# A change to a kernel

A Trainium2 kernel in raw Bass. Each change is traced through the code before it is run; then its result is given, and at the end why.

## The inputs

From the reference program:

~~~python
D_MODEL = 1024
BATCH = 1
SEQ = 1024
DEPTH = 2
DEC_BATCH = 8
DEC_SEQ = 1
PAST_LEN = 2048
PAGE_SIZE = 128
N_MEM = 256
MEM_HEADS = 4
MEM_HD = D_MODEL // MEM_HEADS
FOX_HEADS = 8
FOX_HD = 64
FOX_WIDTH = FOX_HEADS * FOX_HD
Q_BLOCK = 128
POOL_WINDOWS = (2, 4, 8, 16)
POOL_GROUPS = len(POOL_WINDOWS)
POOL_WIDTH = D_MODEL // 2
POOL_GC = POOL_WIDTH // POOL_GROUPS
POOL_BUF = max(POOL_WINDOWS) - 1
SSM_HEADS = 16
SSM_HD = 64
SSM_INNER = SSM_HEADS * SSM_HD
SSM_GROUPS = 2
SSM_STATE = 128
CONV_W = 4
SSM_CHUNK = 128
CONV_CH = SSM_INNER + 2 * SSM_GROUPS * SSM_STATE
GMLP_WIDTH = D_MODEL // 2
GMLP_GROUPS = 4
GMLP_GC = GMLP_WIDTH // GMLP_GROUPS
GMLP_CHUNK = 128
D_FF = -(-8 * D_MODEL // (3 * 256)) * 256
ALPHA = (2 * DEPTH) ** 0.25
BETA = (8 * DEPTH) ** -0.25
LN_EPS = 1e-5
N_AB = (DEPTH + 1) // 2
N_CD = DEPTH // 2
AB_IN = 3 * FOX_WIDTH + FOX_HEADS + POOL_WIDTH
AB_OUT = FOX_WIDTH + POOL_WIDTH
CD_IN = SSM_INNER + CONV_CH + SSM_HEADS + 2 * GMLP_WIDTH
~~~

The reference program's inputs, by name, type and shape:

~~~text
x_prompt: float32 [1, 1024, 1024]
x_sample: float32 [8, 1, 1024]
cache_fox_k: float32 [1, 160, 128, 8, 64]
cache_fox_v: float32 [1, 160, 128, 8, 64]
cache_fox_logf: float32 [1, 160, 128, 8]
state_pool: float32 [1, 8, 15, 512]
state_conv: float32 [1, 8, 3, 1536]
state_ssm: float32 [1, 8, 16, 64, 128]
cache_mem_k: float32 [2, 8, 256, 4, 256]
cache_mem_v: float32 [2, 8, 256, 4, 256]
page_table: int32 [8, 16]
mem_prompt: float32 [1, 256, 1024]
w_in_ab: float32 [1, 1024, 2056]
b_forget: float32 [1, 8]
w_pool: float32 [1, 4, 128, 128]
pool_scale: float32 [1, 512]
w_out_ab: float32 [1, 1024, 1024]
w_in_cd: float32 [1, 1024, 3600]
conv_w: float32 [1, 4, 1536]
conv_b: float32 [1, 1536]
dt_bias: float32 [1, 16]
a_log: float32 [1, 16]
d_skip: float32 [1, 16]
ssm_norm_w: float32 [1, 1024]
gmlp_ln_g: float32 [1, 512]
gmlp_ln_b: float32 [1, 512]
w_spatial: float32 [1, 4, 128, 128]
b_spatial: float32 [1, 4, 128]
w_out_cd: float32 [1, 1536, 1024]
ln_mix_g: float32 [2, 1024]
ln_mix_b: float32 [2, 1024]
w_xq: float32 [2, 1024, 1024]
w_xk: float32 [2, 1024, 1024]
w_xv: float32 [2, 1024, 1024]
w_xo: float32 [2, 1024, 1024]
ln_x_g: float32 [2, 1024]
ln_x_b: float32 [2, 1024]
w_gate: float32 [2, 1024, 2816]
w_up: float32 [2, 1024, 2816]
w_down: float32 [2, 2816, 1024]
ln_ff_g: float32 [2, 1024]
ln_ff_b: float32 [2, 1024]
~~~

## The kernel

This version passes the check below. Parts that the changes do not touch are left out, as marked.

~~~python
from contextlib import ExitStack
import concourse.bass as bass
from concourse import mybir
F32 = mybir.dt.float32
F32R = mybir.dt.float32r
I32 = mybir.dt.int32
ALU = mybir.AluOpType
ACT = mybir.ActivationFunctionType
AX = mybir.AxisListType
RMAX = bass.bass_isa.ReduceOp.max
RADD = bass.bass_isa.ReduceOp.add
ds = bass.ds
P = 128
D = 1024
DC = D // P
SEQ = 1024
NT = SEQ // P
DECB = 8
# ... lines 19 to 24 left out
BIG = 1e30
FH, FD = 8, 64
FW = FH * FD
PAGE, NPG = 128, 16
NPHYS = 160
WINDOWS = (2, 4, 8, 16)
PBUF = 15
# ... lines 32 to 40 left out
def hybrid_step(nc, A, O):
    with ExitStack() as ctx:
        sems = {}
        def sem(name):
            if name not in sems:
                sems[name] = ctx.enter_context(nc.semaphore(name))
            return sems[name]
        def sb(name, shape, dt=F32, at=None):
            return (at or ctx).enter_context(nc.sbuf_tensor(name, shape, dt))
# ... lines 50 to 54 left out
        ident = sb("ident", [P, P])
# ... lines 56 to 63 left out
        nmax = sb("nmax", [P, 8])
        rsum = sb("rsum", [P, 8])
        rinv = sb("rinv", [P, 8])
        st_sum = sb("st_sum", [P, 4, DECB])
        page_idx = sb("page_idx", [1, DECB * NPG], I32)
        lf_new = sb("lf_new", [P, DECB * FH])
        sc_new = sb("sc_new", [1, DECB * FH])
        s_red = sb("s_red", [P, 4, DECB * FH])
# ... lines 72 to 74 left out
        s_new = sb("s_new", [P, 4, DECB])
        inv_cnt = sb("inv_cnt", [P, 4, 16])
        w_small = sb("w_small", [P, DC, SH])
        xs_area = ExitStack()
        xs = sb("xs", [P, 2, DC, TOK], F32R, xs_area)
        rest = ExitStack()
# ... lines 81 to 87 stand in the diff
        prow = sb("prow", [P, 2, P], F32, rest)
        rest.close()
        rest = ExitStack()
        sum_x = sb("sum_x", [P, TOK], F32, rest)
        sum_sq = sb("sum_sq", [P, TOK], F32, rest)
        sq = sb("sq", [P, TOK], F32, rest)
        ln_rest = ExitStack()
        hs = sb("hs", [P, 2, DC, TOK], F32R, ln_rest)
        ln_rest.close()
        ln_rest = ExitStack()
        qx = sb("qx", [P, DC, TOK], F32, ln_rest)
        mem_s = sb("mem_s", [P, 2, DC, NMEM], F32R, ln_rest)
        mkT = sb("mkT", [P, DC, NMEM], F32, ln_rest)
        mem_n = sb("mem_n", [P, 2, D], F32, ln_rest)
        ln_rest.close()
        rest.close()
        xs_area.close()
# ... lines 105 to 119 stand in the diff
        sc_area.close()
        xs_area.close()
        xs_area = ExitStack()
        rows = sb("rows", [FH, 5, TOK], F32, xs_area)
        lf_nat = sb("lf_nat", [P, NT + 1, FH], F32, xs_area)
        xs_area.close()
        xs_area = ExitStack()
        mkv = sb("mkv", [P, 4, 2, D], F32, xs_area)
        qbx = sb("qbx", [P, 2, D], F32, xs_area)
        probx = sb("probx", [P, 2, D], F32, xs_area)
        pTx = sb("pTx", [P, 2, 2 * MH, P], F32, xs_area)
        qn = sb("qn", [DECB, D], F32, xs_area)
        xs_area.close()
        rest = ExitStack()
        sb("beside_xs", [P, 2, DC, TOK], F32R, rest)
        xbc = sb("xbc", [P, 12, TOK], F32, rest)
        acc = sb("acc", [P, 2, TOK], F32, rest)
        work = sb("work", [P, 4, 1024], F32, rest)
        tail = sb("tail", [P, 12, CONVW - 1 + DECB], F32, rest)
        convT = sb("convT", [P, 12, DECB, CONVW - 1], F32, rest)
        dtn = sb("dtn", [P, 2, NT, SH], F32, rest)
        ends = sb("ends", [P, SH, NT], F32, rest)
        sdt = sb("sdt", [P, 2, DC, DECB], F32, rest)
        dec_end = sb("dec_end", [P, NT, SH], F32, rest)
        dec_chunk = sb("dec_chunk", [P, SH, NT], F32, rest)
        ys = sb("ys", [P, DC, DECB], F32, rest)
        rest.close()
        rest = ExitStack()
        sb("beside_xs_too", [P, 2, DC, TOK], F32R, rest)
        sb("under_yd", [P, DC, TOK], F32, rest)
        yd_s = sb("yd_s", [P, 2, 4, TOK], F32R, rest)
        rest.close()
        b_nat = work[:, 0:2].rearrange("p a (i n) -> p (a i) n", n=2 * SN)
        cbT = work[:, 2:4].rearrange("p g (i n) -> p g i n", n=P)
        xs_area = ExitStack()
        xdt = sb("xdt", [P, NT, SI], F32, xs_area)
        hprev = sb("hprev", [P, NT, SI], F32, xs_area)
        xs_area.close()
        xs_area = ExitStack()
        rows16 = sb("rows16", [SH, 6, TOK], F32, xs_area)
        ctail = sb("ctail", [CONVW - 1 + DECB, CCH], F32, xs_area)
        xs_area.close()
        xs_area = ExitStack()
        gv = sb("gv", [P, 4, TOK], F32, xs_area)
        gu = sb("gu", [P, 4, TOK], F32, xs_area)
        sst = sb("sst", [P, DECB, DC, SN], F32, xs_area)
        xs_area.close()
        ps = ctx.enter_context(nc.psum_tensor("ps", [P, 8, 512], F32))
        ps_set = [ps[:, 0:3, 0:TB], ps[:, 3:6, 0:TB]]
        lf_flat = lf_pg[:].rearrange("p b g h -> p (b g h)")
# ... lines 170 to 192 left out
        def loop(eng, n, body):
            if n == 1:
                body(0)
            else:
                with eng.Fori(0, n) as i:
                    body(i)
        def load_pair(sp, g, src0, src1, nk=DC, first=False):
# ... lines 200 to 238 left out
        COL = {"ln_mix_g": 0, "ln_mix_b": 16, "ln_x_g": 32, "ln_x_b": 48, "ln_ff_g": 64,
# ... lines 240 to 243 left out
        q_d = scratch("q_d", [DECB, FW])
        ks_d = scratch("ks_d", [DECB, FH])
        c_d = scratch("c_d", [FH, SEQ])
# ... lines 247 to 256 left out
        def sp_setup(sp):
            for n, name in enumerate(("ln_mix_g", "ln_mix_b", "ln_x_g", "ln_x_b", "ln_ff_g", "ln_ff_b",
                                      "pool_scale", "conv_b", "ssm_norm_w", "gmlp_ln_g", "gmlp_ln_b")):
                src = A[name].rearrange("a (c p) -> (a c) p", p=P)
                sp.dma_start(prow[COL[name]:COL[name] + src.shape[0], 0, :], src).then_inc(sem("rows_in"), 16)
            sp.dma_start(prow[0:48, 1, :], A["conv_w"].rearrange("a j (c p) -> (a j c) p", p=P)).then_inc(sem("rows_in"), 16)
            for n, (t0, m) in enumerate(tiles):
                if n >= 2:
                    sp.wait_ge(sem("xT_ready"), n - 1)
# ... lines 266 to 271 stand in the diff
            sp.dma_start(tiny[0:SH, 2:3], A["a_log"].rearrange("a h -> h a")).then_inc(sem("w_small_in"), 16)
        def pool_setup(pool):
            then = chain(pool, "pool_setup")
            then(pool.memset(ident[:], 0.0))
            then(pool.memset(future[:], 0.0))
            then(pool.memset(ones[:], 1.0))
# ... lines 278 to 286 left out
            pool.affine_select(out=ident[:], in_=ident[:], compare_op=ALU.not_equal, fill=1.0, base=0,
                               pattern=[[-1, P]], channel_multiplier=1).then_inc(sem("const_ready"), 1)
            pool.affine_select(out=future[:], in_=future[:], compare_op=ALU.is_ge, fill=BIG, base=0,
# ... lines 290 to 299 left out
        def pe_setup(pe):
            pe.wait_ge(sem("const_ready"), N_CONST)
            pe.wait_ge(sem("rows_in"), 16 * 12)
            pe.transpose(ps[:, 0, 0:P], prow[:, 0, :], ident[:])
            pe.transpose(ps[:, 0, P:P + 48], prow[0:48, 1, :], ident[0:48, 0:48]).then_inc(pe_steps, mark("colsT_ready"))
            for n, (t0, m) in enumerate(tiles):
# ... lines 306 to 308 left out
                for c in range(DC):
                    mm = pe.transpose(ps[:, 2 + 2 * (n % 2) + c // 4, m * (c % 4):m * (c % 4 + 1)],
                                      xin[0:m, n % 2, P * c:P * (c + 1)], ident[0:m, 0:m])
# ... lines 312 to 333 left out
        def sp_stream(sp, name, src, nk=DC, skip=0):
            g0, n = G0[name], G1[name] - G0[name]
            if skip < n:
                loop(sp, n - skip, lambda i: load_pair(sp, g0 + skip + i, *src(i + skip), nk=nk))
        def pe_stream(pe, name, act_in, nk=DC, n=NB, width=TB):
# ... lines 339 to 346 left out
            loop(pe, cnt, body)
        def act_stream(act, name, evac=None):
# ... lines 349 to 362 left out
            if g0 == 0:
                body(0, first=True)
                loop(act, cnt - 1, lambda i: body(i + 1))
            elif G1[name] == N_PAIRS:
                loop(act, cnt - 1, body)
                body(cnt - 1, last=True)
            else:
                loop(act, cnt, body)
        def dve_stream(dve, name, evac=None):
# ... lines 372 to 381 left out
            if G1[name] == N_PAIRS:
                loop(dve, cnt - 1, body)
                body(cnt - 1, last=True)
            else:
                loop(dve, cnt, body)
# ... lines 387 to 421 left out
        def act_gates(act):
# ... lines 423 to 428 left out
            act.activation(rows[:, 2, :], rows[:, 1, :], ACT.Ln, bias=1.0).then_inc(act_steps, mark("gate_ln"))
# ... lines 430 to 450 left out
        def act_gate_rows(act):
            act.wait_ge(pe_steps, step("lfT_ready"))
            act.copy(lf_nat[:, 0:NT], ps[:, 0, 0:FH * NT].rearrange("p (n h) -> p n h", h=FH)).then_inc(sem("lf_nat_ready"), 1)
            act.copy(lf_nat[0:DECB, NT], ps[0:DECB, 0, FH * NT:FH * (NT + 1)]).then_inc(sem("lf_nat_ready"), 1)
# ... lines 455 to 459 left out
        def sp_naturals(sp):
            sp.dma_start(w_pl[:], A["w_pool"][0].rearrange("g c e -> c g e")).then_inc(sem("w_pool_in"), 16)
            sp.dma_start(kst[0:DECB * PBUF, 0, :],
                         A["state_pool"][0].rearrange("b t c -> (b t) c")).then_inc(sem("w_pool_in"), 16)
            sp.dma_start(O["pool_state_sample"][0, :, 0:PBUF - 1, :], A["state_pool"][0, :, 1:PBUF, :]).then_inc(sem("stored"), 16)
        def pe_naturals(pe):
# ... lines 466 to 480 left out
            for c in range(4):
                mm = pe.transpose(ps[0:PBUF, 7, P * c:P * (c + 1)], proj[:, 12 + c, SEQ - PBUF:SEQ], ident[:])
# ... lines 483 to 485 left out
            for c in range(16):
                mm = pe.transpose(ps[0:DECB, 3 + c // 4, P * (c % 4):P * (c % 4 + 1)], proj[:, c, SEQ:TOK], ident[:])
            mm.then_inc(pe_steps, mark("s_natT_ready"))
        def act_naturals(act):
            for i in range(NT):
# ... lines 491 to 500 left out
                act.dma_start(O["fox_v_prompt"][0, 0, P * i:P * (i + 1)].rearrange("t h d -> t (h d)").rearrange("t (c n) -> t c n", c=4),
                              proj[:, 8:12, P * i:P * (i + 1)]).then_inc(sem("stored"), 16)
            act.wait_ge(pe_steps, step("ulastT_ready"))
            act.copy(ulast[:], ps[0:PBUF, 7, :]).then_inc(act_steps, mark("ulast_ready"))
            act.wait_ge(act_steps, step("ulast_ready"))
            act.dma_start(O["pool_state_prompt"][0, 0], ulast[:]).then_inc(sem("stored"), 16)
            act.wait_ge(pe_steps, step("s_natT_ready"))
            act.copy(s_nat[:], ps[0:DECB, 3:7, :]).then_inc(act_steps, mark("s_nat_ready"))
            act.wait_ge(act_steps, step("s_nat_ready"))
            act.dma_start(q_d, s_nat[:, 0]).then_inc(sem("q_stored"), 16)
            act.dma_start(O["fox_k_sample"][0, :, 0].rearrange("b h d -> b (h d)"), s_nat[:, 1]).then_inc(sem("stored"), 16)
            act.dma_start(O["fox_v_sample"][0, :, 0].rearrange("b h d -> b (h d)"), s_nat[:, 2]).then_inc(sem("stored"), 16)
            act.dma_start(O["pool_state_sample"][0, :, PBUF - 1, :], s_nat[:, 3]).then_inc(sem("stored"), 16)
# ... lines 514 to 518 left out
        def dve_new_scores(dve):
            then = chain(dve, "dve_new_chain")
            dve.wait_ge(act_steps, step("s_nat_ready"))
            then(dve.tensor_tensor(qk[0:DECB, 0, 0], s_nat[:, 0], s_nat[:, 1], ALU.mult))
            dve.tensor_reduce(tiny[0:DECB, 8:8 + FH], qk[0:DECB, 0, 0].rearrange("b (h d) -> b h d", h=FH),
                              AX.X, ALU.add).then_inc(dve_steps, mark("new_scores"))
        def dve_state_sums(dve):
            dve.wait_ge(pe_steps, step("stateT_ready"))
            st = ps[:, 7, 0:4 * DECB * PBUF].rearrange("p (g b t) -> p g b t", g=4, t=PBUF)
            for g, w in enumerate(WINDOWS):
                dve.tensor_reduce(st_sum[:, g], st[:, g, :, PBUF - (w - 1):PBUF], AX.X,
# ... lines 530 to 554 left out
        def pe_pool(pe):
            pe.wait_ge(sem("lf_nat_ready"), 2)
            pe.wait_ge(act_steps, step("s_nat_ready"))
            for g in range(4):
                pe.wait_ge(sem("pool_ready"), g + 1)
                if g >= 2:
                    pe.wait_ge(sem("pool_copied"), g - 1)
# ... lines 562 to 565 left out
        def act_pool(act):
            for g in range(4):
                act.wait_ge(sem("pool_products"), g + 1)
                act.activation(blocks(proj[:, 12 + g]), ps_set[g % 2], ACT.Copy,
                               scale=col("pool_scale", g)).then_inc(sem("pool_copied"), 1)
        N_ATT = FH * NT
        score_ps = [ps[:, 0:2, :].rearrange("p a n -> p (a n)"), ps[:, 2:4, :].rearrange("p a n -> p (a n)")]
        pT_ps = ps[:, 4:6, :].rearrange("p a (b n) -> p (a b) n", n=P)
        def head_rows(h):
            return slice(FD * (h % 2), FD * (h % 2 + 1))
        def act_load_c(act, h):
# ... lines 577 to 579 left out
            act.dma_start(cb[:, h % 2], c_d[h:h + 1, :].to_broadcast([P, SEQ])).then_inc(sem(f"row_loaded{h % 2}"), 16)
        def pool_mask(pool, h):
# ... lines 582 to 584 left out
            pool.tensor_tensor(cbd[:, h % 2], cb[:, h % 2].rearrange("p (i n) -> p i n", n=P),
                               future[:].unsqueeze(1).to_broadcast([P, NT, P]), ALU.add).then_inc(sem("masked"), 1)
        def pe_scores(pe, n):
# ... lines 588 to 591 left out
            for k0 in range(0, P * (i + 1), 512):
                k1 = min(k0 + 512, P * (i + 1))
                mm = pe.matmul(score_ps[n % 2][:, k0:k1], proj[r, h // 2, P * i:P * (i + 1)],
                               proj[r, 4 + h // 2, k0:k1], start=True, stop=True)
            mm.then_inc(sem("scores_ready"), 1)
        def dve_shift(dve, n):
            h, i = divmod(n, NT)
# ... lines 599 to 613 stand in the diff
                              negate=True).then_inc(sem("nmax_ready"), 1)
        def act_exp(act, n):
            k = P * (n % NT + 1)
# ... lines 617 to 636 stand in the diff
            act.wait_ge(sem("pT_ready"), n + 1)
            if n >= 2:
                act.wait_ge(sem("out_ready"), n - 1)
            act.copy(pT[:, n % 2, 0:j], pT_ps[:, 0:j]).then_inc(sem("pT_copied"), 1)
        def pe_values(pe, n):
            h, i = divmod(n, NT)
            pe.wait_ge(sem("pT_copied"), n + 1)
            if n:
                pe.wait_ge(sem("out_copied"), n)
            for j in range(i + 1):
                v0 = P * j + FD * (h % 2)
                mm = pe.matmul(ps[head_rows(h), 6, 0:P], proj[:, 8 + h // 2, v0:v0 + FD],
                               pT[:, n % 2, j], start=(j == 0), stop=(j == i))
            mm.then_inc(sem("out_ready"), 1)
        def act_out(act, n):
            h, i = divmod(n, NT)
            act.wait_ge(sem("out_ready"), n + 1)
            act.copy(proj[head_rows(h), h // 2, P * i:P * (i + 1)],
                     ps[head_rows(h), 6, 0:P]).then_inc(sem("out_copied"), 1)
        page_loaded = [sem("page_loaded0"), sem("page_loaded1")]
# ... lines 657 to 675 stand in the diff
                    sp.dma_start(kpage[:, slot, e], cache[0, ds(page(j + e), 1)].rearrange("a t h d -> (a t) (h d)")
                                 ).then_inc(page_loaded[slot], 16)
            def keys(b2):
                for r in range(2):
                    sp.wait_ge(page_free[0], 8 * b2 + 4 * r + 1)
                    sp.dma_start(qb[:, r], q_d[ds(2 * b2 + r, 1), :].to_broadcast([P, FW])).then_inc(sem(f"q_row_loaded{r}"), 16)
                    for s2 in range(NPG // 4):
                        for slot in range(2):
                            uh = 8 * b2 + 4 * r + s2
                            fill(slot, uh, 4 * uh + 2 * slot, A["cache_fox_k"])
            loop(sp, DECB // 2, keys)
            def values(uh):
                for slot in range(2):
                    fill(slot, N_STEP // 2 + uh, 4 * uh + 2 * slot, A["cache_fox_v"])
            loop(sp, N_STEP // 2, values)
        def pool_keys(pool, u):
            b, slot = u // (NPG // 2), u % 2
# ... lines 693 to 696 left out
            pool.tensor_tensor(qk[:, slot], kpage[:, slot], qb[:, b % 2].unsqueeze(1).to_broadcast([P, 2, FW]),
                               ALU.mult).then_inc(page_free[slot], 1)
        def dve_keys(dve, u):
            b, g, slot = u // (NPG // 2), 2 * (u % (NPG // 2)), u % 2
            dve.wait_ge(page_free[slot], u // 2 + 2)
            dve.tensor_reduce(sc[:, b, :, g:g + 2].rearrange("p h g -> p g h"),
                              qk[:, slot].rearrange("p g (h d) -> p g h d", h=FH), AX.X,
                              ALU.add).then_inc(sem("keys_reduced"), 1)
        def pe_suffix(pe, q):
            pe.wait_ge(sem("lf_loaded"), 16 * DECB * NPG)
            if q:
                pe.wait_ge(sem("suffix_copied"), 2 * q)
            src = lf_flat[:, 256 * q:256 * (q + 1)]
            pe.matmul(ps[:, 7, 0:256], later[:], src, start=True, stop=True)
            pe.matmul(ps[:, 7, 256:512], ones[:], src, start=True, stop=True).then_inc(sem("suffix_ready"), 1)
        def dve_suffix(dve, q):
# ... lines 713 to 717 left out
            dve.tensor_copy(lf_flat[:, 256 * q:256 * (q + 1)], ps[:, 7, 256:512]).then_inc(sem("suffix_copied"), 1)
        def dve_later_pages(dve):
# ... lines 720 to 722 left out
            for g in range(NPG - 2, -1, -1):
                then(dve.tensor_tensor(lf_pg[:, :, g], lf_pg[:, :, g], lf_pg[:, :, g + 1], ALU.add))
            sv = suf.rearrange("p (b g h) -> p b g h", b=DECB, h=FH)
            then(dve.tensor_tensor(sv[:, :, 0:NPG - 1], sv[:, :, 0:NPG - 1], lf_pg[:, :, 1:NPG], ALU.add))
            then(dve.tensor_tensor(sv, sv, lf_new[:].rearrange("p (b h) -> p b h", b=DECB).unsqueeze(2)
                                   .to_broadcast([P, DECB, NPG, FH]), ALU.add))
        def dve_sample_softmax(dve):
            then = chain(dve, "dve_softmax_chain")
            dve.wait_ge(sem("keys_reduced"), N_STEP)
            bh = "p (b h) -> p b h"
            past = sc[:, :, :, 0:NPG]
            sv = suf.rearrange("p (b g h) -> p b h g", b=DECB, h=FH)
            then(dve.tensor_tensor(past, past, sv, ALU.add))
            then(dve.tensor_copy(sc[0:1, :, :, NPG], sc_new[:].rearrange(bh, b=DECB)))
            dve.tensor_reduce(s_red[:, 0].rearrange(bh, b=DECB), sc[:], AX.X, ALU.max).then_inc(dve_steps, mark("s_max_ready"))
            dve.wait_ge(pool_steps, step("s_max_all"))
            dve.tensor_tensor(sc[:], sc[:], s_red[:, 1].rearrange(bh, b=DECB).unsqueeze(3)
                              .to_broadcast([P, DECB, FH, NPG + 1]), ALU.subtract).then_inc(dve_steps, mark("sc_shifted"))
# ... lines 741 to 744 left out
            dve.tensor_tensor(sc[:], sc[:], s_red[:, 3].rearrange(bh, b=DECB).unsqueeze(3)
                              .to_broadcast([P, DECB, FH, NPG + 1]), ALU.mult).then_inc(dve_steps, mark("sc_ready"))
# ... lines 747 to 751 left out
        def act_sample_softmax(act):
            act.wait_ge(dve_steps, step("sc_shifted"))
            act.activation(sc[:], sc[:], ACT.Exp).then_inc(act_steps, mark("sc_exp"))
        s_out = ps[:, 7, 0:64].rearrange("p (c b r) -> p c b r", c=4, r=2)
        def pe_sample_values(pe, u):
            b, slot = u // (NPG // 2), u % 2
            pe.wait_ge(page_loaded[slot], 32 * (N_STEP // 2 + u // 2 + 1))
            if u == 0:
                pe.wait_ge(dve_steps, step("sc_ready"))
                pe.wait_ge(sem("suffix_copied"), 8)
            for e in range(2):
                g = 2 * (u % (NPG // 2)) + e
                for c in range(4):
                    mm = pe.matmul(s_out[:, c, b], kpage[:, slot, e, P * c:P * (c + 1)], sc[:, b, 2 * c:2 * c + 2, g],
                                   start=(u == 0 and e == 0 and c == 0), stop=(u == N_STEP - 1 and e == 1 and c == 3),
                                   skip_group_check=True)
            mm.then_inc(page_free[slot], 1)
        def pe_sample_new(pe):
            pe.matmul(ps[:, 7, 128:192], ones[0:1, :], sc[0:1, :, :, NPG].rearrange("p b h -> p b h"),
                      start=True, stop=True).then_inc(pe_steps, mark("s_values_ready"))
        def dve_sample_out(dve):
            dve.wait_ge(pe_steps, step("s_values_ready"))
            p_new = ps[:, 7, 128:192].rearrange("p (b c r) -> p r c b", b=DECB, r=2)
            for r in range(2):
                rs = slice(FD * r, FD * (r + 1))
                ins = dve.tensor_tensor(s_new[rs], proj[rs, 8:12, SEQ:TOK], p_new[rs, r], ALU.mult)
            chain(dve, "dve_")(ins)
            for r in range(2):
                rs = slice(FD * r, FD * (r + 1))
# ... lines 781 to 786 stand in the diff
            pool.wait_ge(dve_steps, step("new_scores"))
            pool_mask(pool, 0)
            for n in range(N_ATT):
                if n % NT == 4 and n // NT + 1 < FH:
                    pool_mask(pool, n // NT + 1)
                if n < 32:
                    pool_keys(pool, 2 * n)
                    pool_keys(pool, 2 * n + 1)
                if n == 33:
                    pool_sample_softmax(pool)
        def pe_attention(pe):
            pe.wait_ge(sem("lf_nat_ready"), 2)
            pe.wait_ge(act_steps, step("s_nat_ready"))
            pe.wait_ge(sem("v_copied"), NT)
# ... lines 801 to 820 stand in the diff
            act.wait_ge(sem("pool_copied"), 4)
            act_load_c(act, 0)
            act_load_c(act, 1)
            for n in range(N_ATT + 2):
                if n < N_ATT:
# ... lines 826 to 835 stand in the diff
                if k == 0:
                    act.wait_ge(sem("s_att_ready"), 2)
                    act.wait_ge(sem("out_copied"), N_ATT)
                act.copy(xs[:, 0, k], proj[:, AB_CHUNKS[k]]).then_inc(sem("xs_hi"), 1)
        AB_CHUNKS = (0, 1, 2, 3, 12, 13, 14, 15)
        def dve_attention(dve):
            dve.wait_ge(sem("pool_copied"), 4)
            dve.memset(sc[:, :, :, NPG], -BIG).then_inc(dve_steps, mark("sc_cleared"))
            dve.wait_ge(dve_steps, step("sc_cleared"))
            for n in range(N_ATT + 1):
                if n < N_ATT:
# ... lines 847 to 880 left out
        def pool_sums(pool, name, ln):
# ... lines 882 to 902 left out
            loop(pool, cnt, body)
# ... lines 904 to 913 left out
        def act_norm_stats(act, ln):
# ... lines 915 to 917 left out
            act.activation(sum_sq[:], sum_sq[:], ACT.Sqrt, bias=eps[:, 0:1]).then_inc(sem("ln_act_step"), 1)
# ... lines 919 to 934 left out
        def act_norm_affine(act, ln, k):
            g = cols[:, ds(LN_G[ln] + k, 1)]
            b = cols[:, ds(LN_B[ln] + k, 1)]
            act.wait_ge(sem("ln_shifted"), DC * ln + k + 1)
            settle(act)
            act.activation(xs[:, 0, ds(k, 1)].rearrange("p a n -> p (a n)"), chunk(x, k), ACT.Identity, bias=b, scale=g)
            act.activation(chunk(x, k), chunk(x, k), ACT.Identity, bias=b, scale=g).then_inc(sem("ln_x"), 1)
        def dve_norm_lo(dve, ln, k):
            dve.wait_ge(sem("ln_x"), DC * ln + k + 1)
            dve.tensor_tensor(xs[:, 1, ds(k, 1)].rearrange("p a n -> p (a n)"), chunk(x, k),
                              xs[:, 0, ds(k, 1)].bitcast(F32).rearrange("p a n -> p (a n)"),
# ... lines 946 to 954 left out
        def sp_memory(sp, L):
            sp.wait_ge(sem("xs_lo"), XS_LO_MIXER[L])
            sp.dma_start(mem_n[:], A["mem_prompt"][0].rearrange("(a p) d -> p a d", p=P)).then_inc(sem("mem_in"), 16)
# ... lines 958 to 1120 left out
        def act_cross(act, L):
# ... lines 1122 to 1127 left out
            for i in range(NT + 2):
                if i < NT:
# ... lines 1130 to 1133 left out
                    for h in range(MH):
                        m = MH * (i % 2) + h
                        act.activation(probx[:, i % 2, NMEM * h:NMEM * (h + 1)],
                                       ps[:, 2 * (i % 2) + h // 2, NMEM * (h % 2):NMEM * (h % 2 + 1)], ACT.Exp,
                                       bias=nmax[:, m:m + 1], accum_out=rsum[:, m:m + 1]).then_inc(sem("x_exp"), 1)
# ... lines 1139 to 1146 left out
                if i == NT:
                    act.wait_ge(sem("smx_dve_step"), 4 * L + 2)
                    act.activation(smx[:], smx[:], ACT.Exp).then_inc(sem("smx_exp"), 1)
# ... lines 1150 to 1230 left out
        def act_ff(act, L):
            for q, n in enumerate(FF_GROUPS):
                j0 = ff_base(L, q)
                def evac(s, i, g):
# ... lines 1235 to 1238 left out
                    else:
                        act.wait_ge(set_free[1], g + 1)
                        settle(act)
                        act.copy(hs[:, 0, ds(i, 1)].rearrange("p a n -> p (a n)"), sum_x[:]).then_inc(sem("ff_hi"), 1)
# ... lines 1243 to 1295 left out
        def sp_cd_in(sp):
            sp.wait_ge(sem("ln_lo"), DC * 3)
            sp.dma_start(work_state, A["state_conv"][0].rearrange("b j c -> (b j) c")).then_inc(sem("w_small_in"), 16)
# ... lines 1299 to 1303 left out
            sp.dma_start(O["conv_state_sample"][0, :, 0:CONVW - 2], A["state_conv"][0, :, 1:CONVW - 1]).then_inc(sem("stored"), 16)
# ... lines 1305 to 1315 left out
        def act_cd_in(act):
            act.wait_ge(pe_steps, step("convT_turned"))
            act.copy(convT[:], ps[:, 6, 0:288].rearrange("p (c b j) -> p c b j", c=12, b=DECB)).then_inc(act_steps, mark("convT_ready"))
            def spill(name):
                c0, m0, func = SPILL[name]
                def evac(s, i, g):
# ... lines 1322 to 1327 left out
                    act.dma_start(spill_d[ds(c0 + 2 * i + s, 1)].rearrange("a p n -> (a p) n"), acc[:, s]).then_inc(spilled[s], 16)
# ... lines 1329 to 1336 left out
            def body(i, first=False):
                for s in range(2):
# ... lines 1339 to 1348 left out
                    act.activation(blocks(acc[:, s]), ps_set[s], ACT.Identity,
                                   bias=cols[:, ds(COL["conv_b"] + c, 1)],
                                   scale=cols[:, ds(COL["conv_w"] + 36 + c, 1)]).then_inc(set_free[s], 1)
# ... lines 1352 to 1357 left out
        def dve_cd_in(dve):
# ... lines 1359 to 1362 left out
            def taps(s, i, g):
# ... lines 1364 to 1367 left out
                dve.tensor_copy(tail[:, ds(c, 1)].rearrange("p a n -> p (a n)"), raw[:, SEQ - CONVW + 1:TOK]).then_inc(sem("tail_ready"), 1)
# ... lines 1369 to 1426 left out
        def act_cd_prep(act):
# ... lines 1428 to 1435 left out
            act.activation(rows16[:, 2, :], rows16[:, 1, :], ACT.Ln, bias=1.0).then_inc(act_steps, mark("dt_ln"))
# ... lines 1437 to 1439 left out
            act.dma_start(O["conv_state_prompt"][0, 0], ctail[0:CONVW - 1]).then_inc(sem("stored"), 16)
            act.dma_start(O["conv_state_sample"][0, :, CONVW - 2], ctail[CONVW - 1:]).then_inc(sem("stored"), 16)
# ... lines 1442 to 1459 left out
            act.activation(dec_end[:], dec_end[:], ACT.Exp).then_inc(sem("dec_ready"), 1)
            act.activation(dec_chunk[:], ends[:], ACT.Exp).then_inc(sem("dec_ready"), 1)
        def dve_cd_prep(dve):
# ... lines 1463 to 1474 left out
            for q in range(4):
                g, i0 = q // 2, 4 * (q % 2)
                dve.wait_ge(sem("cb_products"), q + 1)
                dve.tensor_tensor(cbT[:, g, i0:i0 + 4], ps[:, 7, :].rearrange("p (i n) -> p i n", n=P),
                                  causal[:].unsqueeze(1).to_broadcast([P, 4, P]), ALU.mult).then_inc(sem("cb_ready"), 1)
# ... lines 1480 to 1483 left out
            for i in range(NT):
                dve.wait_ge(sem("xT_nat"), i + 1)
                b = 2 * (i % 2)
                dve.tensor_tensor(xdt[:, i].rearrange("p (h d) -> p h d", h=SH),
                                  ps[:, b:b + 2, :].rearrange("p a (h d) -> p (a h) d", d=SD),
                                  dtn[:, 0, i].unsqueeze(2).to_broadcast([P, SH, SD]), ALU.mult).then_inc(sem("xdt_ready"), 1)
        def sp_cd_prep(sp):
# ... lines 1491 to 1498 left out
            sp.wait_ge(sem("stored"), 16 * N_STORED_CD)
            sp.sem_inc(sem("rows16_stored"), 1)
        def dve_states(dve):
# ... lines 1502 to 1506 left out
            def weigh(i):
                if i >= 2:
                    dve.wait_ge(sem("state_products"), i - 1)
                dve.tensor_tensor(acc[:, i % 2, 0:SI].rearrange("p (h d) -> p h d", h=SH), xdt[:, i].rearrange("p (h d) -> p h d", h=SH),
                                  dec_end[:, i].unsqueeze(2).to_broadcast([P, SH, SD]), ALU.mult).then_inc(sem("weighed"), 1)
# ... lines 1512 to 1561 left out
        def act_heads(act):
            def e(h):
                act.wait_ge(sem(f"row_loaded{h % 2}"), 16 * (FH // 2 + h // 2 + 1))
                if h >= 2:
                    act.wait_ge(sem("head_products"), h - 1)
                act.activation(ce_buf[h % 2], work[:, h % 2], ACT.Exp).then_inc(sem("head_exp"), 1)
            e(0)
            for h in range(SH):
# ... lines 1570 to 1572 left out
                act.activation(m_buf[h % 2], m_buf[h % 2], ACT.Exp).then_inc(sem("head_seg"), 1)
# ... lines 1574 to 1577 left out
        def dve_heads(dve):
            dve.wait_ge(sem("state_products"), NT)
            def diff(h):
                dve.wait_ge(sem(f"row_loaded{h % 2}"), 16 * (FH // 2 + h // 2 + 1))
                if h >= 2:
                    dve.wait_ge(sem("head_products"), h - 1)
                dve.tensor_tensor(tiled(m_buf[h % 2]), tiled(work[:, h % 2]),
                                  dtn[:, 1, :, h].unsqueeze(2).to_broadcast([P, NT, P]), ALU.subtract).then_inc(sem("head_diff"), 1)
# ... lines 1586 to 1624 left out
        def sp_gmlp(sp):
# ... lines 1626 to 1628 left out
            sp.dma_start(w_sp, A["w_spatial"][0].rearrange("g t s -> t g s")).then_inc(sem("gmlp_in"), 16)
            sp.dma_start(b_sp.rearrange("p g n -> p (g n)"), A["b_spatial"][0].rearrange("g n -> (g n)").unsqueeze(0).to_broadcast([P, GW])).then_inc(sem("gmlp_in"), 16)
            with nc.allow_non_contiguous_dma(reason="8 values"):
                sp.dma_start(first_w, A["w_spatial"][0, :, 0, 0:1].rearrange("g a -> a g").to_broadcast([P, 4])).then_inc(sem("gmlp_in"), 16)
                sp.dma_start(first_b, A["b_spatial"][0, :, 0:1].rearrange("g a -> a g").to_broadcast([P, 4])).then_inc(sem("gmlp_in"), 16)
            sp.dma_start(sst[:].rearrange("p b c n -> p (b c) n"), A["state_ssm"][0].rearrange("b (c r) p n -> (r p) (b c) n", r=2)).then_inc(sem("sst_in"), 16)
            sp.wait_ge(sem("g_shift"), 1 + 4)
            sp.dma_start(bcb, bc_d.rearrange("b n -> (b n)").unsqueeze(0).to_broadcast([P, DECB * GW])).then_inc(sem("bcb_in"), 16)
# ... lines 1637 to 1678 left out
        def act_gmlp(act):
# ... lines 1680 to 1689 left out
            act.activation(wv[1], wv[1], ACT.Sqrt, bias=eps[:, 0:1]).then_inc(act_steps, mark("g_std"))
            for k in range(4):
                act.wait_ge(sem("g_shift"), 1 + k + 1)
                act.activation(gv[:, k], gv[:, k], ACT.Identity, bias=col("gmlp_ln_b", k), scale=col("gmlp_ln_g", k)).then_inc(sem("v_ready"), 1)
# ... lines 1694 to 1702 left out
        def dve_gmlp(dve):
# ... lines 1704 to 1716 left out
            dve.tensor_tensor(wmT, ps[:, 6, :].rearrange("p (g n) -> p g n", g=4),
                              causal[:].unsqueeze(1).to_broadcast([P, 4, P]), ALU.mult).then_inc(dve_steps, mark("wmT_ready"))
# ... lines 1719 to 1741 left out
        def dve_sample_state(dve):
# ... lines 1743 to 1759 left out
            then(dve.tensor_tensor(y, y, dskip[:].unsqueeze(2).to_broadcast([P, DC, DECB]), ALU.mult))
            then(dve.tensor_tensor(y, y, ys[:], ALU.add))
        def dve_gate(dve):
            for c in range(DC):
                dve.wait_ge(sem(f"row_loaded{c % 2}"), 16 * ((FH + SH) // 2 + c // 2 + 1))
# ... lines 1765 to 1776 left out
        def act_gate(act):
# ... lines 1778 to 1784 left out
            act.activation(blocks(wv[2]), ps_set[0], ACT.Sqrt, bias=eps[:, 0:1], scale=1.0 / SI).then_inc(act_steps, mark("rms_root"))
# ... lines 1786 to 1803 left out
        def sp_cd_out(sp, skip):
            wy, wd = kview(A["w_out_cd"][0], (0, SI)), kview(A["w_out_cd"][0], (SI, SI + GW))
            sp_stream(sp, "cd_out_y", lambda i: (wy[:, :, ds(256 * i, P)], wy[:, :, ds(256 * i + P, P)]), skip=skip)
            sp_stream(sp, "cd_out_d", lambda i: (wd[:, :, ds(256 * i, P)], wd[:, :, ds(256 * i + P, P)]), nk=4)
# ... lines 1808 to 1810 left out
        def _(sp):
# ... lines 1812 to 1814 left out
            wo = square(A["w_out_ab"][0])
            load_pair(sp, G0["ab_out"], *wo(0))
            sp_attention(sp)
            for L in range(DEPTH):
# ... lines 1819 to 1821 left out
                else:
                    load_pair(sp, G0["cd_z"], *cd_src("cd_z")(0))
                    sp_cd_in(sp)
                    wy = kview(A["w_out_cd"][0], (0, SI))
# ... lines 1826 to 1832 left out
                wq = square(A["w_xq"][L])
# ... lines 1834 to 1836 left out
                wo = square(A["w_xo"][L])
                load_pair(sp, G0[f"xo{L}"], *wo(0))
                sp_cross(sp, L)
                sp_stream(sp, f"xo{L}", wo, skip=1)
                sp_ff(sp, L)
            sp.wait_ge(sem("stored"), 16 * N_STORED_CD)
            sp.wait_ge(sem("mem_k_prompt_stored"), 16 * DEPTH)
            sp.wait_ge(sem("mem_v_prompt_stored"), 16 * DEPTH)
# ... lines 1845 to 1850 stand in the diff
                    pool_heads(pool)
                pool_sums(pool, ("ab_out", "cd_out_d")[L], 3 * L)
                pool_memory(pool, L, 3 * L)
                pool_cross(pool, L)
                pool_sums(pool, f"xo{L}", 3 * L + 1)
# ... lines 1856 to 1896 left out
        def _(act):
# ... lines 1898 to 1903 left out
            act.dma_start(ks_d, tiny[0:DECB, 8:8 + FH]).then_inc(sem("q_stored"), 16)
# ... lines 1905 to 1961 left out
_INPUTS = ("x_prompt", "x_sample", "cache_fox_k", "cache_fox_v", "cache_fox_logf", "state_pool", "state_conv",
           "state_ssm", "cache_mem_k", "cache_mem_v", "page_table", "mem_prompt", "w_in_ab", "b_forget", "w_pool",
# ... lines 1964 to 1991 left out
~~~

## The check

Each version is built for the chip and then run in the instruction-level simulator with its race detector on. The run must end, and the outputs must be finite and agree with the reference within bounds. A version can fail by a data race, a semaphore race, a deadlock, NaN or inf, wrong values, a read of memory that it has not written, or a refusal by the build. The simulator fills memory that was never written with NaN and refuses most reads of bytes that still belong to an earlier tile.

## Change 1, to the kernel above

~~~diff
--- before.py
+++ after.py
@@ -81,7 +81,8 @@
         proj = sb("proj", [P, 16, TOK], F32, rest)
         kst = sb("kst", [P, 2, FW], F32, rest)
         w_pl = sb("w_pl", [P, 4, P], F32, rest)
-        s_nat = sb("s_nat", [DECB, 4, FW], F32, rest)
+        lf_pg = sb("lf_pg", [P, DECB, NPG, FH], F32, rest)
+        ulast = sb("ulast", [PBUF, FW], F32, rest)
         rest.close()
         rest = ExitStack()
         xin = sb("xin", [P, 2, D], F32, rest)
@@ -105,15 +106,16 @@
         xs_area = ExitStack()
         cb = sb("cb", [P, 2, SEQ], F32, xs_area)
         cbd = sb("cbd", [P, 2, NT, P], F32, xs_area)
-        prob = sb("prob", [P, 2, SEQ], F32, xs_area)
+        prob = sb("prob", [P, 3, SEQ], F32, xs_area)
         pT = sb("pT", [P, 2, NT, P], F32, xs_area)
-        kpage = sb("kpage", [P, 2, 2, FW], F32, xs_area)
+        kp_area = ExitStack()
+        kpage = sb("kpage", [P, 2, 2, FW], F32, kp_area)
+        kp_area.close()
+        s_nat = sb("s_nat", [DECB, 4, FW], F32, xs_area)
         qk = sb("qk", [P, 2, 2, FW], F32, xs_area)
         qb = sb("qb", [P, 2, FW], F32, xs_area)
-        ulast = sb("ulast", [PBUF, FW], F32, xs_area)
         sc_area = ExitStack()
         sc = sb("sc", [P, DECB, FH, NPG + 1], F32, sc_area)
-        lf_pg = sb("lf_pg", [P, DECB, NPG, FH], F32, sc_area)
         sc_area.close()
         sc_area = ExitStack()
         win = sb("win", [P, 2, TOK], F32, sc_area)
@@ -266,6 +268,7 @@
                 src = A["x_prompt"][0, t0:t0 + m, :] if n < NT else A["x_sample"][:, 0, :]
                 sp.dma_start(xin[0:m, n % 2, :], src).then_inc(sem(f"xin_loaded{n % 2}"), 16)
             load_pair(sp, 0, win_ab[:, :, 0:P], win_ab[:, :, P:2 * P], first=True)
+            sp.dma_start(page_idx[:], A["page_table"].rearrange("b g -> (b g)").unsqueeze(0)).then_inc(sem("pages_in"), 16)
             sp.dma_start(w_small[:, :, 0:FH], win_ab[:, :, 3 * FW:3 * FW + FH]).then_inc(sem("w_small_in"), 16)
             sp.dma_start(tiny[0:FH, 0:1], A["b_forget"].rearrange("a h -> h a")).then_inc(sem("w_small_in"), 16)
             sp.dma_start(tiny[0:SH, 1:2], A["dt_bias"].rearrange("a h -> h a")).then_inc(sem("w_small_in"), 16)
@@ -599,15 +602,16 @@
             dve.wait_ge(sem("scores_ready"), n + 1)
             if i == 0:
                 dve.wait_ge(sem("masked"), h + 1)
+            if n >= 3:
+                dve.wait_ge(sem("pT_ready"), n - 2)
             if n >= 2:
-                dve.wait_ge(sem("pT_ready"), n - 1)
                 dve.wait_ge(sem("nmax_ready"), n - 1)
                 dve.wait_ge(sem("exp_done"), n - 1)
             k, t0 = P * i, 2 * (n % 2)
             if i:
-                dve.tensor_tensor_reduce(prob[:, n % 2, 0:k], score_ps[n % 2][:, 0:k], cb[:, h % 2, 0:k], 1.0, -BIG,
+                dve.tensor_tensor_reduce(prob[:, n % 3, 0:k], score_ps[n % 2][:, 0:k], cb[:, h % 2, 0:k], 1.0, -BIG,
                                          ALU.subtract, ALU.max, tmax[:, t0:t0 + 1])
-            dve.tensor_tensor_reduce(prob[:, n % 2, k:k + P], score_ps[n % 2][:, k:k + P], cbd[:, h % 2, i], 1.0, -BIG,
+            dve.tensor_tensor_reduce(prob[:, n % 3, k:k + P], score_ps[n % 2][:, k:k + P], cbd[:, h % 2, i], 1.0, -BIG,
                                      ALU.subtract, ALU.max, tmax[:, t0 + 1:t0 + 2]).then_inc(sem("scores_shifted"), 1)
             dve.wait_ge(sem("scores_shifted"), n + 1)
             dve.tensor_reduce(nmax[:, n % 2:n % 2 + 1], tmax[:, t0 + (0 if i else 1):t0 + 2], AX.X, ALU.max,
@@ -617,20 +621,20 @@
             act.wait_ge(sem("nmax_ready"), n + 1)
             if n >= 2:
                 act.wait_ge(sem("prob_ready"), n - 1)
-            act.activation(prob[:, n % 2, 0:k], prob[:, n % 2, 0:k], ACT.Exp, bias=nmax[:, n % 2:n % 2 + 1],
+            act.activation(prob[:, n % 3, 0:k], prob[:, n % 3, 0:k], ACT.Exp, bias=nmax[:, n % 2:n % 2 + 1],
                            accum_out=rsum[:, n % 2:n % 2 + 1]).then_inc(sem("exp_done"), 1)
         def dve_normalize(dve, n):
             k = P * (n % NT + 1)
             dve.wait_ge(sem("exp_done"), n + 1)
             chain(dve, "dve_")(dve.reciprocal(rinv[:, n % 2:n % 2 + 1], rsum[:, n % 2:n % 2 + 1]))
-            dve.tensor_scalar(prob[:, n % 2, 0:k], prob[:, n % 2, 0:k], rinv[:, n % 2:n % 2 + 1], None,
+            dve.tensor_scalar(prob[:, n % 3, 0:k], prob[:, n % 3, 0:k], rinv[:, n % 2:n % 2 + 1], None,
                               ALU.mult).then_inc(sem("prob_ready"), 1)
         def pe_turn(pe, n):
             pe.wait_ge(sem("prob_ready"), n + 1)
             if n:
                 pe.wait_ge(sem("pT_copied"), n)
             for j in range(n % NT + 1):
-                mm = pe.transpose(pT_ps[:, j], prob[:, n % 2, P * j:P * (j + 1)], ident[:])
+                mm = pe.transpose(pT_ps[:, j], prob[:, n % 3, P * j:P * (j + 1)], ident[:])
             mm.then_inc(sem("pT_ready"), 1)
         def act_turn(act, n):
             j = n % NT + 1
@@ -657,19 +661,14 @@
         page_free = [sem("page_free0"), sem("page_free1")]
         N_STEP = DECB * NPG // 2
         def sp_pages(sp):
-            sp.dma_start(page_idx[:], A["page_table"].rearrange("b g -> (b g)").unsqueeze(0)).then_inc(sem("pages_in"), 16)
             sp.wait_ge(sem("pages_in"), 16)
-            sp.wait_ge(sem("pool_copied"), 4)
             sp.wait_ge(sem("q_stored"), 32)
+            sp.wait_ge(sem("stored"), 16 * 13)
             sp.wait_ge(sem("lf_stored"), 48)
             sp.dma_start(lf_new[:], O["fox_logf_sample"].rearrange("a b t h -> a (b t h)").to_broadcast([P, DECB * FH])).then_inc(sem("new_in"), 16)
             sp.dma_start(sc_new[:], ks_d.rearrange("b h -> (b h)").unsqueeze(0)).then_inc(sem("new_in"), 16)
             def page(j):
                 return sp.value_load(page_idx[0:1, ds(j, 1)], min_val=0, max_val=NPHYS - 1)
-            def gates(j):
-                sp.dma_start(lf_flat[:, ds(FH * j, FH)], A["cache_fox_logf"][0, ds(page(j), 1)].rearrange("a t h -> (a t) h")
-                             ).then_inc(sem("lf_loaded"), 16)
-            loop(sp, DECB * NPG, gates)
             def fill(slot, uh, j, cache):
                 sp.wait_ge(page_free[slot], uh + 1)
                 for e in range(2):
@@ -781,6 +780,13 @@
                 dve.tensor_tensor(proj[rs, 0:4, SEQ:TOK], s_new[rs], s_out[rs, :, :, r], ALU.add).then_inc(sem("s_att_ready"), 1)
         def sp_attention(sp):
             sp_pages(sp)
+        def pool_gates(pool):
+            pool.wait_ge(sem("pages_in"), 16)
+            def gates(j):
+                page = pool.value_load(page_idx[0:1, ds(j, 1)], min_val=0, max_val=NPHYS - 1)
+                pool.dma_start(lf_flat[:, ds(FH * j, FH)], A["cache_fox_logf"][0, ds(page, 1)].rearrange("a t h -> (a t) h")
+                               ).then_inc(sem("lf_loaded"), 16)
+            loop(pool, DECB * NPG, gates)
         def pool_attention(pool):
             pool.sem_inc(page_free[0], 1)
             pool.sem_inc(page_free[1], 1)
@@ -801,20 +807,18 @@
             pe.wait_ge(act_steps, step("ulast_ready"))
             pe.wait_ge(sem("pool_copied"), 4)
             pe_scores(pe, 0)
-            for n in range(N_ATT + 1):
+            for n in range(N_ATT + 2):
                 if n + 1 < N_ATT:
                     pe_scores(pe, n + 1)
-                if n < N_ATT:
-                    pe_turn(pe, n)
-                if n:
-                    pe_values(pe, n - 1)
+                if 1 <= n <= N_ATT:
+                    pe_turn(pe, n - 1)
+                if n >= 2:
+                    pe_values(pe, n - 2)
                 if 8 <= n < 12:
                     pe_suffix(pe, n - 8)
                 if n >= 34:
                     pe_sample_values(pe, 2 * (n - 34))
                     pe_sample_values(pe, 2 * (n - 34) + 1)
-            for u in range(2 * (N_ATT + 1 - 34), N_STEP):
-                pe_sample_values(pe, u)
             pe_sample_new(pe)
         def act_attention(act):
             act.wait_ge(sem("lf_stored"), 48)
@@ -826,10 +830,10 @@
                     act_exp(act, n)
                     if n % NT == NT - 1 and n // NT + 2 < FH:
                         act_load_c(act, n // NT + 2)
+                if 1 <= n <= N_ATT:
+                    act_turn(act, n - 1)
                 if n >= 2:
                     act_out(act, n - 2)
-                if 1 <= n <= N_ATT:
-                    act_turn(act, n - 1)
                 if n == 32:
                     act_sample_softmax(act)
             for k in range(DC):
@@ -1845,6 +1849,7 @@
         @block.gpsimd
         def _(pool):
             pool_setup(pool)
+            pool_gates(pool)
             pool_attention(pool)
             for L in range(DEPTH):
                 if L == 1:
~~~

### Trace

**Step 1. Hunks in order.**
- `rest`: `s_nat` leaves; `lf_pg` and `ulast` enter after `w_pl`.
- `xs_area`: `prob` gets three slots; `s_nat` shares `kpage`'s bytes; `ulast` and `lf_pg` leave; `qk`, `qb`, `sc` and `win` shift.
- `sp_setup`: `page_idx` load moves here (`pages_in`).
- `dve_shift`, `act_exp`, `dve_normalize`, `pe_turn`: `prob` indexed by `n % 3`; `pT_ready` wait is `n - 2` from n = 3.
- `sp_pages`: `pool_copied` wait and gate loop go; `stored >= 16 * 13` enters.
- `pool_gates`: 128 loads into `lf_flat` on the Pool queue, before `pool_attention`.
- `pe_attention`: turn and values one trip later, 66 trips, tail loop gone.
- `act_attention`: `act_turn` before `act_out`.

**Step 2. Space.** TOK is 1032 (SEQ + DECB). `rest` held 66048 + 4096 + 2048 + 8192 = 80384 bytes. It now holds 66048 + 4096 + 2048 + 4096 + 2048 = 78336, so it shrinks.

In the xs area, `cb`, `cbd`, `prob`, `pT`, `kpage`, `qk`, `qb` take 8192 + 8192 + 12288 + 8192 + 8192 + 8192 + 4096 = 57344. With `sc` (4352) that is 61696; with `win` (8256) it is 65600. `xs` took 2·8·1032·4 = 66048 and `proj` starts behind it, so `win` ends 448 bytes short of `proj`. `s_nat` is 4·512·4 = 8192 bytes, exactly `kpage`'s extent at 36864..45056.

**Step 3. `lf_pg` written early.** It sits at 72192..76288 of `rest`. Could an early tenant be there? `xin` and `prow` end near 9216, and `proj`, `kst` and `w_pl` end at 72192. The later `mem_n` (69984..78176) covers it, but `sp_memory` waits `xs_lo`, after attention. Before use, `pe_suffix` waits `lf_loaded >= 16 * DECB * NPG`, the full total of 128 loads, so no partial count is trusted. DVE rewrites `lf_flat` only behind those matmuls.

**Step 4. `pool_gates` operands.** `page_idx` is written by SP's DMA; Pool and SP both wait `pages_in >= 16`, its only increment shown. Each load moves 128 rows of 32 bytes with no cast, HBM to SBUF, legal from GpSimd. The Trainium skill (DMA: Bandwidth & Descriptors) puts such a DMA on the software descriptor path; its semaphore still rises by 16 per DMA. The only wait written in `pool_gates` is on `pages_in`, which SP issues without needing Pool beyond setup constants.

**Step 5. `ulast`.** It is at 76288..78336 and no early buffer covers it. Its reader is the `pool_state_prompt` DMA, counted in `stored`; SP waits that before it can reach `sp_memory`.

**Step 6. `s_nat` under `kpage`.** Is the area free of `xs` when ACT writes it? ACT waits `s_natT_ready`, whose transposes read all 16 chunks of `proj`, thus after the input stream's matmuls. The old `ulast` was written inside the xs area slightly earlier in the same function. `rows` ends at 20640 and `lf_nat` at 20928, below 36864.

Who reads `s_nat` before `fill` overwrites it? Four ACT DMAs and `dve_new_scores`. The initial `pool.sem_inc(page_free[0], 1)` stands before Pool's wait on `new_scores`, so `page_free` does not protect the DVE read. The SP line `sp.wait_ge(sem("q_stored"), 32)` counts `q_d` and `ks_d`; `ks_d` is read out of `tiny[0:DECB, 8:8 + FH]`, the result of `new_scores`. ACT's wait before that DMA is in omitted lines, but its source is that reduction, which follows the read of `s_nat`.

The other three DMAs are on `stored`. Visible increments up to attention: one in `sp_naturals`, eight `fox_v_prompt`, one `pool_state_prompt`, three sample stores: 13. So 208 needs every one in full. Lines 491 to 500 are left out, and a further `stored` there (the K rows) would make 208 ambiguous. `kst` has two slots, so a K store from it would likely use slot semaphores anyway; the printed lines up to attention give exactly 13.

**Step 7. Removed `pool_copied` wait.** It kept gate loads off `win`, which shared bytes with the old `lf_pg`. What SP now writes: `lf_new`, `sc_new` (permanent), `kpage` 36864..45056 and `qb` 53248..57344. `win` begins at 57344, so none touch. `sc` does overlap `win`, but DVE waits `pool_copied >= 4` before the memset.

**Step 8. `prob` with three slots.** n = 3 writes slot 0; its last reader is turn 0; the wait is `pT_ready >= 1`. n = 10 writes slot 1, last read by turn 7; the wait is 8. n = 63 needs 61, turn 60. The two-slot `nmax`, `tmax` and `rsum` keep theirs: `exp_done >= n - 1` covers exp n-2 before `nmax` is rewritten, and `act_exp` waits `prob_ready >= n - 1` before `rsum` is rewritten. All five `prob` sites use `n % 3`.

**Step 9. The pipeline, by hand.**
- PE trip 0: scores 1 only. ACT trip 0: exp 0.
- PE trip 1: scores 2, turn 0. ACT trip 1: exp 1, turn 0.
- PE trip 2: scores 3, turn 1 (`pT_copied >= 1`, ACT trip 1), values 0. ACT trip 2: exp 2, turn 1, out 0.
- Trip n: turn n-1 needs normalize n-1, whose exp is in ACT trip n-1, and `pT_copied >= n-1`, from ACT trip n-1. Values n-2 need `pT_copied >= n-1` and out n-3, both ACT trip n-1. ACT's turn n-1 needs PE turn n-1, issued before values n-2, so ACT's new order matches PE's.
- Trip 64: turn 63, values 62. Trip 65: values 63; ACT trip 65 does out 63.

`pT` is two-deep: turn m waits `out_ready >= m - 1`, values m-2. Banks 4, 5 and 6 keep `pT_copied` and `out_copied`. There is no cycle.

**Step 10. Side work.** Sample values run u = 0,1 at n = 34 to 62,63 at n = 65: all 64, so the removed tail is covered. Could suffix or softmax now block? DVE's placement is left out. PE trip 9 issues scores 10 before suffix 1, so DVE trip 10 (shift 10, `pT_ready >= 8`; normalize 9) is reachable while PE is held. With ACT held at n = 32 on `sc_shifted`, exp 32, turn 31 and out 30 are done; shift 34 needs `pT_ready >= 32`, PE trip 32. Before trip 34's sample values PE has issued scores 35, so DVE reaches normalize 34. The third slot repays the later turn.

**Step 11. After attention.** ACT rewrites `xs` only after `s_att_ready >= 2` and `out_copied >= N_ATT`, behind every `prob`, `pT` and `kpage` read.

**Step 12. Weighing.** No printed line leads to a fault. The riskiest new access is the page load into `kpage` over `s_nat`; `sp.wait_ge(sem("stored"), 16 * 13)` together with `q_stored >= 32` closes it. Doubt remains over the omitted `stored` increments and the Pool-queue dynamic loads. The forecast is a pass; a semaphore race on `stored` is the next likeliest result.

Verdict before the run: it passes the check (chance of passing: 82 in 100).

### Result

The version passed the check.

## Why change 1 passed

A near version read memory that it had not written, or went out of bounds:

~~~text
RuntimeError: Attempt to read data for sbuf tensor proj (id: 33) accessed memory that's potentially conflicting with
  - win (line 49, 
~~~

From that version to this one:

~~~diff
--- before.py
+++ after.py
@@ -83,4 +83,5 @@
         w_pl = sb("w_pl", [P, 4, P], F32, rest)
         lf_pg = sb("lf_pg", [P, DECB, NPG, FH], F32, rest)
+        ulast = sb("ulast", [PBUF, FW], F32, rest)
         rest.close()
         rest = ExitStack()
@@ -114,5 +115,4 @@
         qk = sb("qk", [P, 2, 2, FW], F32, xs_area)
         qb = sb("qb", [P, 2, FW], F32, xs_area)
-        ulast = sb("ulast", [PBUF, FW], F32, xs_area)
         sc_area = ExitStack()
         sc = sb("sc", [P, DECB, FH, NPG + 1], F32, sc_area)
~~~

The tightest place is the byte area below `proj`. `xs` takes 2·8·1032·4 = 66048 bytes per partition (TOK read as SEQ + DECB), and `proj` is allocated directly behind it. Change 1 grows `prob` to three slots (12288 bytes) and gives `s_nat` the bytes of `kpage`. Up to the end of `qb` the area is then 57344 bytes. `win` adds 8256 and ends at 65600, which is 448 bytes short of `proj`.

The line that keeps this right is `ulast = sb("ulast", [PBUF, FW], F32, rest)`. In the near version `ulast` stood after `qb` in `xs_area`. Its 2048 bytes pushed `win` to 59392..67648, so its last 1600 bytes covered the start of `proj`. The message names exactly this pair: a read of `proj` conflicting with `win`. The two lines that moved `ulast` are the only difference.

The new home holds too: `ulast` lies at 76288..78336 of `rest`, behind `lf_pg`. The later `mem_n` reaches 78176, but its load waits on `xs_lo`, after attention. The deciding rule, that live tensors must not share bytes, comes from the message and the code's nested areas. With `prob` at two slots, the passing kernel kept `ulast` in `xs_area`, and `win` ended at 63552.

The trace in hindsight. The forecast was right. Step 2 decided it: 57344 + 8256 = 65600 against 66048 recounts correctly, and it is the margin that the near version lost. Step 12 ranked the `kpage` over `s_nat` load as riskiest; the near run shows `win` against `proj` instead, closed in step 2. Step 6 rested on left-out lines for the total of 13 on `stored`, and step 10 on the unprinted placement of DVE's work. The pass settles both for the simulator only; a chip run is not run.

To carry over. When a buffer is enlarged inside a nested allocation area, add up that area's bytes to the end of its last tenant and compare with the start of the live tensor behind it. When a buffer moves out to make room, check the later tenants of its new bytes.
